# A change to a kernel

A Trainium2 kernel in raw Bass. Each change is traced through the code before it is run; then its result is given, and at the end why.

## The inputs

From the reference program:

~~~python
D_MODEL = 2048
BATCH = 1
SEQ = 512
DEPTH = 1
DEC_BATCH = 8
DEC_SEQ = 1
PAST_LEN = 1024
PAGE_SIZE = 128
N_HEADS = 16
HEAD_DIM = 64
ATTN_WIDTH = N_HEADS * HEAD_DIM
IDX_HEADS = 16
IDX_DIM = 64
TOPK_MAX = 256
POOL_WINDOWS = (2, 4, 8, 16)
POOL_GROUPS = 4
POOL_WIDTH = D_MODEL // 2
POOL_GROUP_WIDTH = POOL_WIDTH // POOL_GROUPS
POOL_STATE_LEN = 15
D_FF = 4 * D_MODEL
Q_BLOCK = 128
EPS = 1e-6
IN_WIDTHS = (ATTN_WIDTH, ATTN_WIDTH, ATTN_WIDTH, IDX_HEADS * IDX_DIM, IDX_DIM, IDX_HEADS, POOL_WIDTH, D_MODEL, D_MODEL)
N_IN = 3 * ATTN_WIDTH + IDX_HEADS * IDX_DIM + IDX_DIM + IDX_HEADS + POOL_WIDTH + 2 * D_MODEL
kernel_name = 'dsa_pool_gated_hybrid'
_drawn_inputs = setup_inputs
def setup_inputs(seed: int = 0) -> dict:
    key = jax.random.key(seed)
    ks = jax.random.split(key, 20)
    f32 = jnp.float32
    n_pages = PAST_LEN // PAGE_SIZE
    n_used = DEC_BATCH * n_pages
    n_pool = n_used + max(1, n_used // 4)
    def nrm(k, shape, scale):
        return jax.random.normal(k, shape, f32) * scale
    page_table = jax.random.permutation(ks[6], n_pool)[:n_used].reshape(DEC_BATCH, n_pages).astype(jnp.int32)
    return {
        'x_prompt': nrm(ks[0], (BATCH, SEQ, D_MODEL), 1.0),
        'x_sample': nrm(ks[1], (DEC_BATCH, DEC_SEQ, D_MODEL), 1.0),
        'cache_k': nrm(ks[2], (DEPTH, n_pool, PAGE_SIZE, N_HEADS, HEAD_DIM), 1.0),
        'cache_v': nrm(ks[3], (DEPTH, n_pool, PAGE_SIZE, N_HEADS, HEAD_DIM), 1.0),
        'cache_kidx': nrm(ks[4], (DEPTH, n_pool, PAGE_SIZE, IDX_DIM), 1.0),
        'state_pool': nrm(ks[5], (DEPTH, DEC_BATCH, POOL_STATE_LEN, POOL_WIDTH), 1.0),
        'page_table': page_table,
        'norm_mix_g': 1.0 + nrm(ks[7], (DEPTH, D_MODEL), 0.1),
        'w_in': nrm(ks[8], (DEPTH, D_MODEL, N_IN), D_MODEL ** -0.5),
        'b_gate': nrm(ks[9], (DEPTH, 2, D_MODEL), 0.1),
        'w_attn_out': nrm(ks[10], (DEPTH, ATTN_WIDTH, D_MODEL), ATTN_WIDTH ** -0.5),
        'w_pool_group': nrm(ks[11], (DEPTH, POOL_GROUPS, POOL_GROUP_WIDTH, POOL_GROUP_WIDTH), POOL_GROUP_WIDTH ** -0.5),
        'pool_scale': 1.0 + nrm(ks[12], (DEPTH, POOL_WIDTH), 0.1),
        'w_pool_out': nrm(ks[13], (DEPTH, POOL_WIDTH, D_MODEL), POOL_WIDTH ** -0.5),
        'w_out': nrm(ks[14], (DEPTH, D_MODEL, D_MODEL), D_MODEL ** -0.5),
        'norm_ffn_g': 1.0 + nrm(ks[15], (DEPTH, D_MODEL), 0.1),
        'w_up': nrm(ks[16], (DEPTH, D_MODEL, D_FF), D_MODEL ** -0.5),
        'w_down': nrm(ks[17], (DEPTH, D_FF, D_MODEL), D_FF ** -0.5),
        'norm_final_g': 1.0 + nrm(ks[18], (D_MODEL,), 0.1),
    }
def setup_inputs(seed=0):
    import zlib
    import numpy as np
    out = dict(_drawn_inputs(seed))
    spreads = {}
    factors = {'b_gate': 2.983}
    for name, (base, spread) in spreads.items():
        noise = np.random.default_rng([zlib.crc32(name.encode()), seed]).standard_normal(out[name].shape)
        drawn = base * np.exp(spread * noise) if base else spread * noise
        out[name] = __import__('jax').numpy.asarray(drawn.astype(out[name].dtype))
    for name, factor in factors.items():
        out[name] = (out[name] * factor).astype(out[name].dtype)
    return out
~~~

## The kernel

This version passes the check below. Parts that the changes do not touch are left out, as marked.

~~~python
from contextlib import ExitStack
import concourse.bass as bass
from concourse import mybir
F32 = mybir.dt.float32
F32R = mybir.dt.float32r
I32 = mybir.dt.int32
U32 = mybir.dt.uint32
ALU = mybir.AluOpType
ACT = mybir.ActivationFunctionType
AX = mybir.AxisListType
P = 128
D = 2048
SEQ = 512
NB = 8
PAST = 1024
PAGE = 128
NPG = PAST // PAGE
NPOOL = 80
NH = 16
HD = 64
AW = NH * HD
NJ = AW // P
PW = 1024
NSTATE = 15
FF = 4 * D
EPS = 1e-6
KD = D // P
HC = SEQ // 2 + NB // 2
HP = SEQ // 2
TOPK_P = min(256, SEQ // 4)
TOPK_S = min(256, (PAST + 1) // 4)
OFF_Q, OFF_K, OFF_V, OFF_QI = 0, AW, 2 * AW, 3 * AW
OFF_KI = 4 * AW
OFF_WI = OFF_KI + HD
OFF_U = OFF_WI + NH
OFF_G = OFF_U + PW
NEG = -1e30
TAKEN = -3e38
N_X = 0
N_U = 1
N_QI = N_U + PW // 256
N_GA = N_QI + AW // 256
GA_PAIRS = 8
N_QKV = N_GA + GA_PAIRS
QKV_IT = AW // 256
N_GB = N_QKV + 4 * QKV_IT
GB_PAIRS = 2 * D // 256 - GA_PAIRS - QKV_IT
N_C = N_GB + GB_PAIRS
C_PAIRS = D // 256
N_D = N_C + C_PAIRS
D_PAIRS = D // 256
N_E = N_D + D_PAIRS
FFG = 1024
E_GROUPS = FF // FFG
UP_PAIRS = FFG // 256
DN_PAIRS = D // 512
E_PAIRS = UP_PAIRS + DN_PAIRS
GATES_A, GATES_Q, GATES_B = 0, GA_PAIRS, GA_PAIRS + QKV_IT
def program(nc, x_prompt, x_sample, cache_k, cache_v, cache_kidx, state_pool, page_table, norm_mix_g, w_in,
# ... lines 60 to 63 left out
    def sem(name):
        return ctx.enter_context(nc.semaphore(name))
# ... lines 66 to 69 left out
    SM = R2 + 66560
    def at(name, shape, dt, off):
        return nc.alloc_sbuf_tensor_at(name, shape, dt, offset=base + off)
    raw = at("raw", [P, 2, 4096], F32, 0)
# ... lines 74 to 95 left out
    mgh = at("mgh", [P, KD, 2, HC], F32R, R2)
    mgl = at("mgl", [P, KD, 2, HC], F32R, R2 + 33280)
# ... lines 98 to 105 left out
    BOFF = [0, 128, 384, 768]
# ... lines 107 to 117 left out
    rS = at("rS", [P, 512], F32, R2C + 13312)
    w128 = at("w128", [P, NB, NH], F32, R2C + 15360)
    SC = at("SC", [P, 2, NB, 4], F32, R2C + 15872)
    wd = at("wd", [NH, NB, NH], F32, R2C + 16128)
    snt = at("snt", [NB, NH, NB], F32, R2C + 16640)
    kin = at("kin", [P, 4, HD], F32, SM + 5472)
    qT = at("qT", [P, 2, SEQ], F32, R2C + 5120)
    kT = at("kT", [P, 2, SEQ], F32, R2C + 9216)
    vT = at("vT", [P, SEQ], F32, R2C + 13312)
    vn = at("vn", [P, 2, 4, P], F32, R2C + 15360)
    pr = at("pr", [P, 2, SEQ], F32, R2C + 19456)
    pT = at("pT", [P, 2, SEQ], F32, R2C + 23552)
    on = at("on", [P, 4, P], F32, R2C + 27648)
    kn = at("kn", [P, 4, P], F32, R2C + 29696)
    kv = at("kv", [P, 4, AW], F32, R2C)
    qb = at("qb", [P, 2, AW], F32, R2C + 16384)
    prod = at("prod", [P, AW], F32, R2C + 24576)
    vN = at("vN", [NB, AW], F32, R2C + 28672)
    ident = at("ident", [P, P], F32, SM)
    ones = at("ones", [P, P], F32, SM + 512)
    vecT = at("vecT", [P, 72], F32, SM + 1024)
    gst = at("gst", [P, 2, 2, HC], F32, SM + 1312)
    scS = at("scS", [NB, PAST + 1], F32, SM + 5472)
    gab = at("gab", [P, 2, 2, 2, HC], F32, SM + 1312)
    Sall = at("Sall", [P, 2, P], F32, SM + 5472)
    pS = at("pS", [P, 257], F32, SM + 6496)
    pTs = at("pTs", [P, 2, P], F32, SM + 7552)
    vec = at("vec", [72, P], F32, SM + 5472)
    uNs = at("uNs", [NB, PW], F32, R2C + 19648)
    uNp = gst[0:NSTATE].rearrange("p s f c -> p (s f c)")[:, 0:PW]
    off = SM + 9632
    def small(name, shape, dt=F32):
        nonlocal off
        n = 4
        for s in shape[1:]:
            n *= s
        t = at(name, shape, dt, off)
        off += (n + 31) // 32 * 32
        assert off <= SM + 14170, off
        return t
    uS = small("uS", [P, NJ, NB])
    qS = small("qS", [P, NJ, NB])
    kS = small("kS", [P, NJ, NB])
    vS = small("vS", [P, NJ, NB])
    ws = small("ws", [P, NJ, NB])
    utail = small("utail", [P, NJ, NSTATE])
    qiB = small("qiB", [P, 2, NJ, NB])
    wN = small("wN", [P, 4, NH])
    kiS = small("kiS", [P, NB])
    wS = small("wS", [NH, NB])
    wNS = small("wNS", [NB, NH])
    kiNs = small("kiNs", [NB, HD])
    ss = small("ss", [P, 8])
    rstd = small("rstd", [P, 8])
    rms = small("rms", [P, 8])
    eps = small("eps", [P, 1])
    m8 = small("m8", [P, 8])
    held = small("held", [1, 16])
    dheld = small("dheld", [1, 16])
    i8 = small("i8", [NB, 8], U32)
    tabI = small("tabI", [NB, NPG], I32)
    tabF = small("tabF", [NB, NPG])
    dlt = small("dlt", [NB, NPG])
    tabG = small("tabG", [P, NB], I32)
    gidF = small("gidF", [P, NB])
    gidI = small("gidI", [P, NB], U32)
    pmI = small("pmI", [P, 1], I32)
    pmF = small("pmF", [P, 1])
    rowsI = small("rowsI", [P, 2 * NB], U32)
    kbT = small("kbT", [P, 2, NB])
    nbias = small("nbias", [NB, 2])
    sn = small("sn", [NB, NH])
    pn = small("pn", [NB, NH])
    pd = small("pd", [NB, NB, NH])
    nm = small("nm", [P, 2])
    rs = small("rs", [P, 4])
    rinv = small("rinv", [P, 4])
    idxf = at("idxf", [NB, TOPK_S], F32, R2C + 32256)
    rowf = at("rowf", [NB, TOPK_S], F32, SM + 8576)
    posf = at("posf", [NB, 2, TOPK_S], F32, R2C + 5120)
    PP = ctx.enter_context(nc.psum_tensor("PP", [P, 2, 2, 512], F32))
    AB = ctx.enter_context(nc.psum_tensor("AB", [P, 4, 512], F32))
    g_dram = nc.dram_tensor("gates_scratch", [4 * KD // 2, P, 2 * HC], F32, kind="Internal").ap()
    q_dram = nc.dram_tensor("q_scratch", [NB, AW], F32, kind="Internal").ap()
    sn_dram = nc.dram_tensor("snew_scratch", [NB, NH], F32, kind="Internal").ap()
    pn_dram = nc.dram_tensor("pnew_scratch", [NB, NH], F32, kind="Internal").ap()
    win = w_in[0].rearrange("(k p) n -> p k n", p=P)
    wao = w_attn_out[0].rearrange("(k p) n -> p k n", p=P)
    wpo = w_pool_out[0].rearrange("(k p) n -> p k n", p=P)
    wo = w_out[0].rearrange("(k p) n -> p k n", p=P)
    wup = w_up[0].rearrange("(k p) n -> p k n", p=P)
    wdn = w_down[0].rearrange("(k p) n -> p k n", p=P)
    xpr = x_prompt[0].rearrange("(t p) d -> p t d", p=P)
    xsm = x_sample.rearrange("(f b) o d -> b f (o d)", f=2)
    kout = k_prompt[0, 0].rearrange("(t p) h d -> p t (h d)", p=P)
    vout = v_prompt[0, 0].rearrange("(t p) h d -> p t (h d)", p=P)
    kiout = kidx_prompt[0, 0].rearrange("(t p) d -> p t d", p=P)
    kc_rows = cache_k[0].rearrange("g o h d -> (g o) (h d)")
    vc_rows = cache_v[0].rearrange("g o h d -> (g o) (h d)")
    kic_rows = cache_kidx[0].rearrange("g (r o) d -> (g r) (o d)", o=8)
    st_in = state_pool[0]
    raw_in = [sem("raw_in0"), sem("raw_in1")]
    hi_done = sem("hi_done")
    lo_done = sem("lo_done")
    pe_halves = sem("pe_halves")
    drained = [sem("drained0"), sem("drained1")]
    s_vec = sem("vec_in")
    s_x = [sem(f"x_in{t}") for t in range(5)]
# ... lines 226 to 279 left out
    s_ko = sem("k_rows_stored")
    s_vo = sem("v_rows_stored")
    s_qst = sem("q_rows_stored")
    s_qb = [sem("q_broadcast0"), sem("q_broadcast1")]
    s_qbu = sem("q_broadcast_used")
    s_kv = [sem(f"cache_rows_in{i}") for i in range(4)]
    s_kvu = sem("cache_k_rows_used")
    s_vvu = sem("cache_v_rows_used")
    s_snn = sem("new_scores_ready")
    s_sno = sem("new_scores_stored")
    s_sni = sem("new_scores_in")
    s_sall = sem("sample_scores_ready")
    s_st1 = sem("sample_scores_transposed")
    s_smx = sem("sample_maximum_ready")
    s_sex = sem("sample_probabilities_ready")
    s_spn = sem("sample_probabilities_normalized")
    s_pno = sem("new_probabilities_stored")
    s_pni = sem("new_probabilities_in")
    s_st2 = sem("sample_probabilities_transposed")
    s_spt = sem("sample_probabilities_drained")
    s_so = sem("sample_outputs_ready")
    s_att = sem("sample_outputs_drained")
    s_ch = sem("merge_input_high")
    s_cl = sem("merge_input_low")
    s_gin = [sem("gates_a_in"), sem("gates_b_in")]
    s_m = sem("merged_ready")
    s_mh = sem("merged_high")
    s_ml = sem("merged_low")
    s_xr = [sem("x_residual_in0"), sem("x_residual_in1")]
    s_xrt = sem("x_residual_transposed")
    s_xrd = sem("x_residual_drained")
    s_h = sem("h_written")
    s_hsq = sem("h_squared")
    s_hss = sem("h_squares_summed")
    s_z2 = sem("z2_ready")
    s_z2h = sem("z2_high")
    s_z2l = sem("z2_low")
    s_ru = sem("ffn_relu")
    s_rq = sem("ffn_squared")
    s_fh = sem("ffn_high")
    s_fl = sem("ffn_low")
    s_hd = sem("h_updated")
    s_gf = sem("final_gain_in")
    s_hs = sem("sample_columns_copied")
    s_yt = sem("y_transposed")
    s_yd = sem("y_drained")
    s_yss = sem("y_squares_summed")
    s_yn = sem("y_normalized")
    s_yo = [sem("y_stored0"), sem("y_stored1")]
# ... lines 329 to 337 left out
        def __init__(self, eng, s):
            self.eng, self.s, self.n, self.it, self.per = eng, s, 0, None, 0
        def mark(self, ins):
            ins.then_inc(self.s, 1)
            self.n += 1
        def wait(self):
            self.eng.wait_ge(self.s, self.n if self.it is None else self.it * self.per + self.n)
        def then(self, ins):
            self.mark(ins)
            self.wait()
        def enter(self, it, per):
            self.it, self.per, self.start = it, per, self.n
        def leave(self, times):
            assert self.n == self.start + self.per, (self.n - self.start, self.per)
            self.n = self.start + times * self.per
            self.it = None
    def wide(u_half):
        return lambda slot: raw[:, slot, :].rearrange("p (k c) -> p k c", k=KD)[:, :, 128 * u_half:128 * u_half + 128]
    def tall(u_half):
        return lambda slot: raw[:, slot, :].rearrange("p (k c) -> p k c", k=8)[:, :, 256 * u_half:256 * u_half + 256]
    def raw_unit(kind, u):
        return (wide if kind == "wide" else tall)(u % 2)((u // 2) % 2)
    def part(t, kind, u):
        return t[:, u % 2, :].rearrange("p (k c) -> p k c", k=KD if kind == "wide" else 8)
    STEPS = [(jj, i, hh) for jj in range(2) for i in range(4) for hh in range(2)]
# ... lines 363 to 381 left out
    DR_D = N_C + 2 * C_PAIRS
    DR_E = DR_D + D_PAIRS
    TIMELINE = qkv_timeline()
# ... lines 385 to 389 left out
    def _(sp):
# ... lines 391 to 403 left out
        def slot_free(n):
            sp.wait_ge(lo_done, n * 2 - 2)
        def load(n, par, dst, src):
            sp.dma_start(dst, src).then_inc(raw_in[par], 16)
        def wide_dst(par):
            return raw[:, par, :].rearrange("p (k c) -> p k c", k=KD)
        def tall_dst(par):
            return raw[:, par, :].rearrange("p (k c) -> p k c", k=8)
        load(0, 0, raw[:, 0, 0:KD * 80].rearrange("p (k c) -> p k c", k=KD), win[:, :, OFF_KI:OFF_KI + 80])
# ... lines 413 to 442 left out
        with sp.Fori(0, C_PAIRS // 2) as it:
            for k in range(2):
# ... lines 445 to 447 left out
                for f, w in enumerate((wao, wpo)):
                    sp.dma_start(tall_dst(par)[:, :, 256 * f:256 * f + 256],
                                 w[:, :, bass.ds(it * 512 + 256 * k, 256)]).then_inc(raw_in[par], 16)
        with sp.Fori(0, D_PAIRS // 2) as it:
            for k in range(2):
# ... lines 453 to 478 left out
    def landed(n):
        par = n % 2
        c = sum(2 if N_C <= m < N_C + C_PAIRS else 1 for m in range(par, n + 1, 2))
        return 16 * c
    @block.scalar
    def _(act):
        def split_high(u, kind="wide", it=None, per=0):
            n = u // 2
            due = landed(n)
            if it is None:
                act.wait_ge(raw_in[n % 2], due)
                if u >= 2:
                    act.wait_ge(pe_halves, 2 * (u - 1))
            else:
                act.wait_ge(raw_in[n % 2], it * (landed(n + per // 2) - due) + due)
                act.wait_ge(pe_halves, it * (2 * per) + 2 * (u - 1))
            act.activation(part(hi, kind, u), raw_unit(kind, u), ACT.Copy).then_inc(hi_done, 1)
        def rows(t):
            return t.rearrange("p f c -> p (f c)")
        holds = 0
        def hold():
            nonlocal holds
            act.copy(held[0:1, holds % 16:holds % 16 + 1], eps[0:1, :])
            holds += 1
        for t in range(4):
            act.wait_ge(s_x[t], 16)
            if t:
                act.wait_ge(s_ss, t)
            act.activation(AB[:, :, :], xt[:, t, :], ACT.Square, accum_out=ss[:, t:t + 1]).then_inc(s_ss, 1)
            act.wait_ge(s_ss, t + 1)
            if t == 0:
                act.wait_ge(s_eps, 1)
            act.activation(rms[:, t:t + 1], ss[:, t:t + 1], ACT.Sqrt, scale=1.0 / D, bias=eps[:, :]).then_inc(s_rms, 1)
        act.wait_ge(s_x[4], 16)
        for f in range(2):
            act.wait_ge(s_ss, 4 + f)
            act.activation(AB[0:4, :, :], xs[:, f, :], ACT.Square, accum_out=ss[0:4, 4 + f:5 + f]).then_inc(s_ss, 1)
            act.wait_ge(s_ss, 5 + f)
            act.activation(rms[0:4, 4 + f:5 + f], ss[0:4, 4 + f:5 + f], ACT.Sqrt, scale=1.0 / D, bias=eps[0:4, :])\
# ... lines 518 to 527 left out
        for m in range(KD):
            act.wait_ge(s_xT, m + 1)
            act.activation(zh[:, m, :, :], PP[:, m % 2, :, 0:HC], ACT.Copy, scale=vecT[:, m:m + 1]).then_inc(s_zh, 1)
        for u in range(2 * N_U, 2 * N_QI):
            split_high(u)
# ... lines 533 to 536 left out
        with act.Fori(0, 2) as it:
            for k in range(4):
                split_high(2 * N_QI + k, "wide", it, 4)
        act.wait_ge(drained[0], N_GA)
        act.wait_ge(drained[1], N_GA)
        act.dma_start(qiB[HD:P, 0, :, :], qiB[0:HD, 0, :, :]).then_inc(s_qib, 16)
        act.dma_start(qiB[0:HD, 1, :, :], qiB[HD:P, 1, :, :]).then_inc(s_qib, 16)
# ... lines 544 to 553 left out
        for b in range(NB):
            act.wait_ge(s_kgt, b + 1)
            if b >= 2:
                act.wait_ge(s_ssc, b - 1)
            act.activation(kT2[:, b % 2, :], AB[:, 2, :], ACT.Copy).then_inc(s_kgd, 1)
        act.wait_ge(s_uo, 32)
        def gate(u, slot, stored, bias_ap, dst, it=None, per=0):
# ... lines 561 to 566 left out
            act.activation(gst[:, slot, :, :], PP[:, u % 2, :, 0:HC], ACT.Sigmoid, bias=bias_ap)\
                .then_inc(drained[u % 2], 1)
            if it is None:
                act.wait_ge(drained[u % 2], u // 2 + 1)
            else:
                act.wait_ge(drained[u % 2], it * (per // 2) + (u // 2 + 1))
            act.dma_start(dst, rows(gst[:, slot, :, :])).then_inc(s_gout[slot], 16)
        with act.Fori(0, GA_PAIRS // 2) as it:
            for k in range(4):
                split_high(2 * N_GA + k + 1, "wide", it, 4)
                gate(2 * N_GA + k, k % 2, it * 32 + 16 * (k // 2), vecT[:, bass.ds(it * 4 + (32 + k), 1)],
                     g_dram[it * 4 + k], it, 4)
        with act.Fori(0, QKV_IT) as it:
            for t, kind, x in TIMELINE:
                if kind == "unit" and x[1] == 1:
                    split_high(2 * N_QKV + x[0] + 1, "wide", it, 8)
                elif kind == "drain" and x[0] >= 6:
                    s = x[0] - 6
                    gate(2 * N_QKV + x[0], s, it * 16 + 16 * GA_PAIRS,
                         vecT[:, bass.ds(it * 2 + (32 + 2 * GATES_Q + s), 1)],
                         g_dram[it * 2 + (2 * GATES_Q + s)], it, 8)
                elif kind == "turn":
                    jj, i, hh = STEPS[x]
                    act.wait_ge(s_mx, it * 16 + (x + 1))
                    act.activation(pr[:, x % 2, 0:P * (i + 1)], pr[:, x % 2, 0:P * (i + 1)], ACT.Exp, scale=-1.0,
                                   bias=nm[:, x % 2:x % 2 + 1], accum_out=rs[:, x % 4:x % 4 + 1]).then_inc(s_ex, 1)
                elif kind == "knat":
                    act.wait_ge(s_a3d, it * A3_PER + (A3_AT[(kind, x)] + 1))
                    act.dma_start(kout[:, :, bass.ds(it * 256 + P * x, P)], kn[:, :, :]).then_inc(s_ko, 16)
                elif kind == "vnat":
                    act.wait_ge(s_a3d, it * A3_PER + (A3_AT[(kind, x)] + 1))
                    act.dma_start(vout[:, :, bass.ds(it * 256 + P * x, P)], vn[:, x, :, :]).then_inc(s_vo, 16)
        for m in range(2 * GB_PAIRS):
            u = 2 * N_GB + m
            split_high(u + 1, "wide" if m < 2 * GB_PAIRS - 1 else "tall")
            gate(u, m % 2, 16 * (GA_PAIRS + QKV_IT + m // 2), vecT[:, 32 + 2 * GATES_B + m:33 + 2 * GATES_B + m],
                 g_dram[2 * GATES_B + m])
            if m == 4:
                act.wait_ge(s_smx, 1)
                act.activation(pS[:, :], pS[:, :], ACT.Exp, scale=HD ** -0.5, bias=nm[:, 0:1],
                               accum_out=rs[:, 0:1]).then_inc(s_sex, 1)
        act.wait_ge(pe_halves, 4 * N_C)
        act.wait_ge(s_att, 2)
        for j in range(NJ):
            act.activation(ath[:, j, :, :], attnT[:, j, :, :], ACT.Copy).then_inc(s_ch, 1)
        for j in range(NJ):
            act.activation(plh[:, j, :, :], poolT[:, j, :, :], ACT.Copy).then_inc(s_ch, 1)
        def load_gates(c):
            for f in range(2):
                act.dma_start(gab[:, f, :, :, :].rearrange("p m f c -> p m (f c)"),
                              g_dram[bass.ds(c * 2 + KD * f, 2)].rearrange("m p c -> p m c")).then_inc(s_gin[f], 16)
        act.wait_ge(s_gout[0], 16 * KD)
        act.wait_ge(s_gout[1], 16 * KD)
        load_gates(0)
        def merge(k, it, last=False):
            u = 2 * N_C + k
            if isinstance(it, int):
                split_high(u + 4 * it + 1, "wide" if last else "tall")
            else:
                split_high(u + 1, "tall", it, 4)
            if k % 2 == 1:
                for e in range(2):
                    act.wait_ge(s_m, it * 4 + (k - 1 + e + 1))
                    hold()
                    act.activation(mgh[:, it * 4 + (k - 1 + e), :, :], gab[:, 0, e, :, :], ACT.Copy).then_inc(s_mh, 1)
                if not last:
                    act.wait_ge(s_ml, it * 4 + (k + 1))
                    load_gates(it * 2 + (k // 2 + 1))
        with act.Fori(0, C_PAIRS // 2 - 1) as it:
            for k in range(4):
                merge(k, it)
        for k in range(4):
            merge(k, C_PAIRS // 2 - 1, last=(k == 3))
        def residual_in(m, s):
            act.dma_start(xres[:, s, :, :], xpr[:, :, bass.ds(m * P, P)]).then_inc(s_xr[s], 16)
            act.dma_start(xress[:, s, :, :], xsm[:, :, bass.ds(m * P, P)]).then_inc(s_xr[s], 16)
        def residual(k, it, last):
            act.wait_ge(s_xrt, it * 4 + (k + 1))
            hold()
            act.activation(h[:, it * 4 + k, :, :], AB[:, 0:2, 0:HC], ACT.Copy).then_inc(s_xrd, 1)
            if not last:
                residual_in(it * 4 + (k + 2), k % 2)
            if isinstance(it, int):
                split_high(2 * N_D + 4 * it + k + 1)
                act.wait_ge(drained[k % 2], DR_D + 2 * it + k // 2 + 1)
            else:
                split_high(2 * N_D + k + 1, "wide", it, 4)
                act.wait_ge(drained[k % 2], it * 2 + (DR_D + k // 2 + 1))
            hold()
            act.activation(sq[:, k % 2, :, :], h[:, it * 4 + k, :, :], ACT.Square).then_inc(s_hsq, 1)
        act.wait_ge(pe_halves, 4 * N_D)
        residual_in(0, 0)
        residual_in(1, 1)
        with act.Fori(0, KD // 4 - 1) as it:
            for k in range(4):
                residual(k, it, False)
        for k in range(4):
            residual(k, KD // 4 - 1, k >= 2)
        act.wait_ge(s_hss, 1)
        act.activation(rmsb[:, :, :], AB[:, 2:4, 0:HC], ACT.Sqrt, scale=1.0 / D, bias=eps[:, :]).then_inc(s_rms, 1)
        for m in range(KD):
            act.wait_ge(s_z2, m + 1)
            act.activation(z2h[:, m, :, :], z2[:, m % 2, :, :], ACT.Copy).then_inc(s_z2h, 1)
        def group(it, last):
            for c in range(2 * E_PAIRS):
                v = c + 1
                if not (last and v == 2 * E_PAIRS):
                    kind = "tall" if 2 * UP_PAIRS <= v < 2 * E_PAIRS else "wide"
                    if last:
                        split_high(2 * N_E + 2 * E_PAIRS * it + v, kind)
                    else:
                        split_high(2 * N_E + v, kind, it, 2 * E_PAIRS)
                if c < 2 * UP_PAIRS:
                    act.wait_ge(pe_halves, it * (4 * E_PAIRS) + 2 * (2 * N_E + c + 1))
                    act.activation(gab[:, 0, c % 2, :, :], PP[:, c % 2, :, 0:HC], ACT.Relu)\
                        .then_inc(drained[c % 2], 1)
                    act.wait_ge(s_rq, it * NJ + (c + 1))
                    act.activation(fh[:, c, :, :], gab[:, 1, c % 2, :, :], ACT.Copy).then_inc(s_fh, 1)
        with act.Fori(0, E_GROUPS - 1) as it:
            group(it, False)
        group(E_GROUPS - 1, True)
        for t in range(5):
            np_ = P if t < 4 else NB
            act.wait_ge(s_yd, t + 1)
            act.activation(ysq[0:np_, :], yrow[0:np_, t % 2, :], ACT.Square, accum_out=ss[0:np_, t:t + 1])\
                .then_inc(s_yss, 1)
            act.wait_ge(s_yss, t + 1)
# ... lines 694 to 701 left out
        def split_low(u, kind="wide", it=None, per=0):
            pool.wait_ge(hi_done, u + 1 if it is None else it * per + (u + 1))
            pool.tensor_tensor(part(lo, kind, u), raw_unit(kind, u), part(hi, kind, u).bitcast(F32), ALU.subtract)\
                .then_inc(lo_done, 1)
# ... lines 706 to 731 left out
                ins = pool.tensor_tensor(part(lo, "wide", u)[:, :, a:b], rx[:, :, src],
                                         part(hi, "wide", u)[:, :, a:b].bitcast(F32), ALU.subtract)
# ... lines 734 to 738 left out
        def causal(i):
            v = blk_bias[i][:, P * i:P * i + P]
            pool.affine_select(out=v, in_=v, compare_op=ALU.is_ge, fill=NEG, base=0, pattern=[[-1, P]],
                               channel_multiplier=1).then_inc(s_msk, 1)
# ... lines 743 to 745 left out
        def gather_ki(b):
            if b >= 2:
                pool.wait_ge(s_kgt, b - 1)
            pool.indirect_dma_start(out=kg[:, b % 2, :], out_offset=None, in_=kic_rows,
                                    in_offset=bass.IndirectOffsetOnAxis(ap=gidI[:, b:b + 1], axis=0))\
                .then_inc(s_kg[b % 2], 16)
# ... lines 752 to 769 left out
        def gather_kv(g):
            if g >= 4:
                if g - 4 < 16:
                    pool.wait_ge(s_kvu, g - 3)
                else:
                    pool.wait_ge(s_vvu, (g - 20) // 2 + 1)
            q = g % 16
            pool.indirect_dma_start(out=kv[:, g % 4, :], out_offset=None, in_=kc_rows if g < 16 else vc_rows,
                                    in_offset=bass.IndirectOffsetOnAxis(
                                        ap=rowsI[:, (q % 2) * NB + q // 2:(q % 2) * NB + q // 2 + 1], axis=0))\
                .then_inc(s_kv[g % 4], 16)
        def load_qb(b):
            if b >= 2:
                pool.wait_ge(s_kvu, 2 * (b - 1))
            pool.dma_start(qb[:, b % 2, :], q_dram[b:b + 1, :].to_broadcast([P, AW])).then_inc(s_qb[b % 2], 16)
# ... lines 785 to 843 left out
    def _(dve):
        order = Order(dve, v_ord)
        then = order.then
        def halves(t):
            return t.rearrange("p (f c) -> p f c", f=2)
        dve.memset(eps[:, :], EPS).then_inc(s_eps, 1)
        for t in range(6):
            dve.wait_ge(s_rms, t + 1)
            s, q = (slice(0, P), t) if t < 4 else (slice(0, 4), t)
            row = xt[:, t, :] if t < 4 else xs[:, t - 4, :]
            then(dve.reciprocal(rstd[s, q:q + 1], rms[s, q:q + 1]))
            dve.tensor_scalar(row, row, rstd[s, q:q + 1], None, ALU.mult).then_inc(s_xn, 1)
        dve.wait_ge(s_vecT, 1)
        dve.tensor_copy(vecT[:, :], PP[:, 1, 1, 0:72]).then_inc(s_vecd, 1)
        dve.wait_ge(s_vecd, 1)
        for m in range(KD):
# ... lines 860 to 881 left out
        dve.tensor_copy(halves(kiT[:, :]), PP[:, 0, :, 0:HP])
        dve.tensor_copy(kiS[:, :].rearrange("p (f c) -> p f c", f=2), PP[:, 0, :, HP:HC]).then_inc(drained[0], 1)
        dve.wait_ge(pe_halves, 4)
        sc = (NH ** -0.5) * (HD ** -0.5)
        dve.tensor_scalar(halves(wiT[:, :]), PP[0:NH, 1, :, 0:HP], sc, None, ALU.mult)
        dve.tensor_scalar(wS[:, :].rearrange("p (f c) -> p f c", f=2), PP[0:NH, 1, :, HP:HC], sc, None, ALU.mult)\
            .then_inc(drained[1], 1)
        def ki_natural():
            dve.wait_ge(s_nt, 1)
            dve.tensor_copy(kin[:, :, :], AB[:, 0, 0:256].rearrange("p (t d) -> p t d", t=4))
            dve.tensor_copy(kiNs[:, :], AB[0:NB, 0, 256:320])
            dve.tensor_copy(wN[:, :, :], AB[:, 0, 320:384].rearrange("p (t d) -> p t d", t=4))
            dve.tensor_copy(wNS[:, :], AB[0:NB, 0, 384:400]).then_inc(s_nd, 1)
        def group_out(g):
            dve.wait_ge(s_grp, g + 1)
            for e in range(2):
                ins = dve.tensor_scalar(poolT[:, 2 * g + e, :, :], AB[:, 2 * e:2 * e + 2, 0:HC],
                                        vecT[:, 64 + 2 * g + e:65 + 2 * g + e], None, ALU.mult)
            ins.then_inc(s_grpd, 1)
        ki_natural()
        for j in range(NJ):
# ... lines 903 to 906 left out
            dve.tensor_copy(uS[:, j, :].rearrange("p (f c) -> p f c", f=2), PP[:, u % 2, :, HP:HC])\
                .then_inc(drained[u % 2], 1)
            dve.wait_ge(drained[u % 2], u // 2 + 1)
            order.mark(dve.tensor_copy(utail[:, j, :], ub[:, 0, 528 - NSTATE:528]))
            cur = 0
# ... lines 912 to 926 left out
        with dve.Fori(0, 2) as it:
            for k in range(4):
# ... lines 929 to 933 left out
                dve.tensor_copy(qiB[HD:P, 1, it * 4 + k, :].rearrange("p (f c) -> p f c", f=2),
                                PP[HD:P, u % 2, :, HP:HC]).then_inc(drained[u % 2], 1)
        group_out(3)
        dve.wait_ge(s_nt, 2)
# ... lines 938 to 956 left out
        for r in range(2):
# ... lines 958 to 960 left out
            dve.tensor_reduce(SC[:, r, :, :].rearrange("p b c -> p (b c)"),
                              rS[:, :].rearrange("p (n h) -> p n h", h=NH), AX.X, ALU.add).then_inc(s_ssr, 1)
            dve.wait_ge(s_ssr, r + 1)
        dve.wait_ge(s_sst, 1)
# ... lines 965 to 972 left out
        then(dve.tensor_tensor(sn[:, :], sn[:, :], wNS[:, :], ALU.mult))
        dve.tensor_reduce(scS[:, PAST:PAST + 1], sn[:, :], AX.X, ALU.add).then_inc(s_ssd, 1)
        dve.wait_ge(s_ssd, 1)
        for i in range(1, 4):
# ... lines 977 to 1003 left out
        with dve.Fori(0, QKV_IT) as it:
            order.enter(it, 16)
            for t, kind, x in TIMELINE:
                if kind == "drain" and x[0] < 6:
# ... lines 1008 to 1011 left out
                    dve.tensor_copy(few[:, it * 2 + jj, :].rearrange("p (f c) -> p f c", f=2),
                                    PP[:, u % 2, :, HP:HC]).then_inc(drained[u % 2], 1)
                elif kind in ("knat", "vnat"):
                    dve.wait_ge(s_ko if kind == "knat" else s_vo, it * 32 + 16 * x)
# ... lines 1016 to 1054 left out
        then(dve.tensor_reduce(sn[:, :], prod[0:NB, :].rearrange("p (h d) -> p h d", d=HD), AX.X, ALU.add))
        dve.tensor_scalar(sn[:, :], sn[:, :], nbias[:, 1:2], None, ALU.add).then_inc(s_snn, 1)
        for g in range(2 * NB):
            b, f = g // 2, g % 2
# ... lines 1059 to 1062 left out
            then(dve.tensor_reduce(Sall[:, f, NH * b:NH * b + NH], prod[:, :].rearrange("p (h d) -> p h d", d=HD),
                                   AX.X, ALU.add))
        for f in range(2):
            v = Sall[:, f, :].rearrange("p (b h) -> p b h", b=NB)
            dve.tensor_tensor(v, v, kbT[:, f, :].unsqueeze(2).to_broadcast([P, NB, NH]), ALU.add)\
                .then_inc(s_sall, 1)
        dve.wait_ge(s_st1, 1)
# ... lines 1070 to 1072 left out
        dve.tensor_scalar(nm[:, 0:1], nm[:, 1:2], -(HD ** -0.5), None, ALU.mult).then_inc(s_smx, 1)
        dve.wait_ge(s_sex, 1)
        then(dve.reciprocal(rinv[:, 0:1], rs[:, 0:1]))
        dve.tensor_scalar(pS[:, :], pS[:, :], rinv[:, 0:1], None, ALU.mult).then_inc(s_spn, 1)
        dve.wait_ge(s_st2, 1)
        dve.tensor_copy(pTs[:, :, :], AB[:, 0, 0:256].rearrange("p (f c) -> p f c", f=2)).then_inc(s_spt, 1)
        dve.wait_ge(s_pni, 16)
        dve.tensor_tensor(pd[:, :, :], ident[0:NB, 0:NB].unsqueeze(2).to_broadcast([NB, NB, NH]),
                          pn[:, :].unsqueeze(1).to_broadcast([NB, NB, NH]), ALU.mult).then_inc(s_spt, 1)
        dve.wait_ge(s_vvu, NB)
        for e in range(2):
            src = AB[HD * e:HD * e + HD, 3, 0:P].rearrange("p (f b j e) -> p e f j b", f=2, b=4, j=NJ)
            for f in range(2):
                ins = dve.tensor_copy(attnT[HD * e:HD * e + HD, :, f, HP:HC], src[:, e, f])
            ins.then_inc(s_att, 1)
        for j in range(2 * NJ):
            full, high, low = (attnT, ath, atl) if j < NJ else (poolT, plh, pll)
            dve.wait_ge(s_ch, j + 1)
            dve.tensor_tensor(low[:, j % NJ, :, :], full[:, j % NJ, :, :], high[:, j % NJ, :, :].bitcast(F32),
                              ALU.subtract).then_inc(s_cl, 1)
        with dve.Fori(0, C_PAIRS // 2) as it:
            for kk in range(2):
                for f in range(2):
                    u = 2 * N_C + 2 * kk + f
                    dve.wait_ge(s_gin[f], it * 32 + 16 * (kk + 1))
                    for e in range(2):
                        dve.wait_ge(pe_halves, it * 8 + (2 * u + 1 + e))
                        dve.tensor_tensor(gab[:, f, e, :, :], PP[:, e, :, 0:HC], gab[:, f, e, :, :], ALU.mult)\
                            .then_inc(drained[e], 1)
                for e in range(2):
                    dve.wait_ge(drained[e], it * 4 + (N_C + 2 * kk + 2))
                    dve.tensor_tensor(gab[:, 0, e, :, :], gab[:, 0, e, :, :], gab[:, 1, e, :, :],
                                      ALU.add).then_inc(s_m, 1)
                for e in range(2):
                    dve.wait_ge(s_mh, it * 4 + (2 * kk + e + 1))
                    dve.tensor_tensor(mgl[:, it * 4 + (2 * kk + e), :, :], gab[:, 0, e, :, :],
                                      mgh[:, it * 4 + (2 * kk + e), :, :].bitcast(F32), ALU.subtract)\
                        .then_inc(s_ml, 1)
        dve.wait_ge(pe_halves, 4 * N_D)
        then(dve.memset(ssum[:, :, :], 0.0))
        with dve.Fori(0, KD // 4) as it:
            for k in range(4):
                dve.wait_ge(s_xrd, it * 4 + (k + 1))
                dve.wait_ge(pe_halves, it * 8 + 2 * (2 * N_D + k + 1))
                hm = h[:, it * 4 + k, :, :]
                dve.tensor_tensor(hm, PP[:, k % 2, :, 0:HC], hm, ALU.add).then_inc(drained[k % 2], 1)
                dve.wait_ge(s_hsq, it * 4 + (k + 1))
                dve.tensor_tensor(ssum[:, :, :], ssum[:, :, :], sq[:, k % 2, :, :], ALU.add).then_inc(s_ssum, 1)
                dve.wait_ge(s_ssum, it * 4 + (k + 1))
        dve.wait_ge(s_rms, 7)
        then(dve.reciprocal(rstdb[:, :, :], rmsb[:, :, :]))
        for m in range(KD + 1):
            if m < KD:
                dve.scalar_tensor_tensor(out=z2[:, m % 2, :, :], in0=h[:, m, :, :], scalar=vecT[:, 16 + m:17 + m],
                                         in1=rstdb[:, :, :], op0=ALU.mult, op1=ALU.mult).then_inc(s_z2, 1)
            if m:
                dve.wait_ge(s_z2h, m)
                dve.tensor_tensor(z2l[:, m - 1, :, :], z2[:, (m - 1) % 2, :, :],
                                  z2h[:, m - 1, :, :].bitcast(F32), ALU.subtract).then_inc(s_z2l, 1)
                dve.wait_ge(s_z2l, m)
        with dve.Fori(0, E_GROUPS) as it:
            for c in range(2 * UP_PAIRS):
                dve.wait_ge(drained[c % 2], it * (UP_PAIRS + 2 * DN_PAIRS) + (DR_E + c // 2 + 1))
                dve.tensor_tensor(gab[:, 1, c % 2, :, :], gab[:, 0, c % 2, :, :], gab[:, 0, c % 2, :, :], ALU.mult)\
                    .then_inc(s_rq, 1)
                dve.wait_ge(s_fh, it * NJ + (c + 1))
                dve.tensor_tensor(fl[:, c, :, :], gab[:, 1, c % 2, :, :], fh[:, c, :, :].bitcast(F32),
                                  ALU.subtract).then_inc(s_fl, 1)
                dve.wait_ge(s_fl, it * NJ + (c + 1))
            for c in range(2 * DN_PAIRS):
                u = 2 * N_E + 2 * UP_PAIRS + c
                for e in range(2):
                    hm = h[:, 2 * c + e, :, :]
                    dve.wait_ge(pe_halves, it * (4 * E_PAIRS) + (2 * u + 1 + e))
                    dve.tensor_tensor(hm, PP[:, e, :, 0:HC], hm, ALU.add).then_inc(drained[e], 1)
            last = UP_PAIRS + 2 * DN_PAIRS
            for e in range(2):
                dve.wait_ge(drained[e], it * last + (DR_E + last))
        dve.tensor_copy(hS[:, :, :].rearrange("p m (f c) -> p m f c", f=2), h[:, :, :, HP:HC]).then_inc(s_hs, 1)
        for t in range(5):
# ... lines 1153 to 1165 left out
    def _(pe):
        def at_(it, a, b):
            return b if it is None else it * a + b
        def unit(u, kind, moving, tiles_before, it=None, per=0, dper=0, hooks=None, ready=None):
# ... lines 1170 to 1172 left out
            for e in range(cols):
                slot = u % 2 if kind == "wide" else e
                nb = tiles_before[slot] if kind == "wide" else tiles_before[slot]
                if it is not None or nb:
                    pe.wait_ge(drained[slot], at_(it, dper, nb))
                for k in range(nk):
                    if ready:
# ... lines 1180 to 1189 left out
        def z(k):
            return zh[:, k], zl[:, k]
        def before(u):
            return [(u + 1) // 2, u // 2]
        pe.wait_ge(s_const, 1)
        pe.wait_ge(s_vec, 64)
        pe.transpose(PP[:, 1, 1, 0:72], vec[:, :], ident[0:72, 0:72]).then_inc(s_vecT, 1)
        pe.wait_ge(s_xn, 6)
        for m in range(KD):
# ... lines 1199 to 1215 left out
        def z_ready(k):
            pe.wait_ge(s_zl, k + 1)
# ... lines 1218 to 1220 left out
        def naturals_ki():
            pe.wait_ge(drained[0], 1)
            pe.wait_ge(drained[1], 1)
            for t in range(4):
                pe.transpose(AB[:, 0, HD * t:HD * t + HD], kiT[0:HD, P * t:P * t + P], ident[0:HD, 0:HD])
                pe.transpose(AB[:, 0, 320 + NH * t:320 + NH * t + NH], wiT[:, P * t:P * t + P], ident[0:NH, 0:NH])
            pe.transpose(AB[0:NB, 0, 256:320], kiS[0:HD, :], ident[0:HD, 0:HD])
            pe.transpose(AB[0:NB, 0, 384:400], wS[:, :], ident[0:NH, 0:NH]).then_inc(s_nt, 1)
# ... lines 1229 to 1254 left out
        mm.then_inc(s_nt, 1)
        pe.wait_ge(drained[0], N_GA)
        pe.wait_ge(drained[1], N_GA)
        pe.wait_ge(s_nd, 2)
        for c in range(48):
# ... lines 1260 to 1263 left out
            pe.matmul(AB[:, c % 2, 0:P * (i + 1)], qiT[r:r + HD, hd // 2, P * i:P * i + P],
                      kiT[r:r + HD, 0:P * (i + 1)], start=True, stop=True).then_inc(s_isc, 1)
        pe.wait_ge(s_wbc, 1)
        pe.matmul(AB[:, 3, 0:NB * NH], ones[0:NH, :], wd[:, :, :].rearrange("p b h -> p (b h)"), start=True,
                  stop=True).then_inc(s_wbd, 1)
        pe.wait_ge(s_irl, 48)
        pe.wait_ge(s_qib, 32)
        def turn_ki(b):
            pe.wait_ge(s_kg[b % 2], 16 * (b // 2 + 1))
            if b:
                pe.wait_ge(s_kgd, b)
            for c in range(4):
                mm = pe.transpose(AB[:, 2, P * c:P * c + P], kg[:, b % 2, P * c:P * c + P], ident[:, :])
            mm.then_inc(s_kgt, 1)
# ... lines 1278 to 1293 left out
        pe.matmul(AB[0:NB, 0, 0:P], kiS[0:HD, :], qiB[0:HD, :, :, :].rearrange("p r j b -> p (r j b)"), start=True,
                  stop=True).then_inc(s_sst, 1)
        with pe.Fori(0, GA_PAIRS // 2) as it:
            for k in range(4):
# ... lines 1298 to 1300 left out
        with pe.Fori(0, QKV_IT) as it:
            def a3_turn(kind, x):
                pe.wait_ge(s_a3d, it * A3_PER + A3_AT[(kind, x)])
            def side(kind, x):
                if kind == "knat":
                    a3_turn(kind, x)
                    pe.wait_ge(drained[x % 2], it * 4 + ((2 * N_QKV + 2 + x) // 2 + 1))
                    for t in range(4):
                        mm = pe.transpose(AB[:, 3, P * t:P * t + P], kT[:, x, P * t:P * t + P], ident[:, :])
                    mm.then_inc(s_a3, 1)
                elif kind == "vnat":
                    a3_turn(kind, x)
                    pe.wait_ge(drained[x % 2], it * 4 + ((2 * N_QKV + 4 + x) // 2 + 1))
                    for t in range(4):
                        mm = pe.transpose(AB[:, 3, P * t:P * t + P], vT[:, P * t:P * t + P], ident[:, :])
                    mm.then_inc(s_a3, 1)
                elif kind == "score":
# ... lines 1318 to 1320 left out
                    pe.matmul(AB[:, x % 2, 0:P * (i + 1)], qT[r:r + HD, jj, P * i:P * i + P],
                              kT[r:r + HD, jj, 0:P * (i + 1)], start=True, stop=True).then_inc(s_sc, 1)
                elif kind == "turn":
                    jj, i, hh = STEPS[x]
# ... lines 1325 to 1352 left out
        def rows_turn():
            for f in range(2):
                pe.transpose(AB[:, 0, NB * f:NB * f + NB], rowf[:, P * f:P * f + P], ident[0:NB, 0:NB])
                mm = pe.transpose(AB[:, 0, 2 * NB + NB * f:2 * NB + NB * f + NB], idxf[:, P * f:P * f + P],
                                  ident[0:NB, 0:NB])
            mm.then_inc(s_rowT, 1)
        def natural(src, n):
            pe.wait_ge(s_a3d, QKV_IT * A3_PER)
            pe.wait_ge(s_nd, n - 1)
            for j in range(NJ):
                mm = pe.transpose(AB[0:NB, 2 + j // 4, P * (j % 4):P * (j % 4) + P], src[:, j, :], ident[:, :])
            mm.then_inc(s_nt, 1)
        def turn_scores():
            pe.wait_ge(s_sall, 2)
            pe.wait_ge(s_rowd, 1)
            for f in range(2):
                mm = pe.transpose(AB[:, 0, P * f:P * f + P], Sall[:, f, :], ident[:, :])
            mm.then_inc(s_st1, 1)
        def turn_probs():
            pe.wait_ge(s_spn, 1)
            for f in range(2):
                mm = pe.transpose(AB[:, 0, P * f:P * f + P], pS[:, P * f:P * f + P], ident[:, :])
            mm.then_inc(s_st2, 1)
# ... lines 1376 to 1396 left out
        def merge_in(f):
            high, low = ((ath, atl), (plh, pll))[f]
            return lambda k: (high[:, k], low[:, k])
        with pe.Fori(0, C_PAIRS // 2) as it:
            for k in range(4):
                def ready(c, k=k):
                    pe.wait_ge(s_cl, c + 1 + (NJ if k % 2 else 0))
                unit(2 * N_C + k, "tall", merge_in(k % 2), [N_C + k, N_C + k], it, 4, 4,
                     ready=ready if k < 2 else None)
        def residual(it, k):
            def go():
                pe.wait_ge(s_xr[k % 2], it * 64 + 32 * (k // 2 + 1))
                if k == 0:
                    pe.wait_ge(s_xrd, it * 4)
                else:
                    pe.wait_ge(s_xrd, it * 4 + k)
                for t in range(4):
                    pe.transpose(AB[:, t // 2, P * (t % 2):P * (t % 2) + P], xres[:, k % 2, t, :], ident[:, :])
                for f in range(2):
                    mm = pe.transpose(AB[:, f, HP:HC], xress[:, k % 2, f, :], ident[0:4, 0:4])
                mm.then_inc(s_xrt, 1)
            return go
# ... lines 1419 to 1421 left out
                def ready(c):
                    if c >= KD - 2:
                        pe.wait_ge(s_ml, c + 1)
# ... lines 1425 to 1430 left out
        per = UP_PAIRS + 2 * DN_PAIRS
        with pe.Fori(0, E_GROUPS) as it:
            for c in range(2 * UP_PAIRS):
                def ready(k):
                    pe.wait_ge(s_z2l, k + 1)
# ... lines 1436 to 1438 left out
                def ready(k):
                    pe.wait_ge(s_fl, it * NJ + (k + 1))
# ... lines 1441 to 1443 left out
        for e in range(2):
            pe.wait_ge(drained[e], DR_E + E_GROUPS * per)
        for t in range(5):
            bank = PP if t % 2 == 0 else AB
# ... lines 1448 to 1457 left out
_INS = ['x_prompt', 'x_sample', 'cache_k', 'cache_v', 'cache_kidx', 'state_pool', 'page_table', 'norm_mix_g', 'w_in',
        'b_gate', 'w_attn_out', 'w_pool_group', 'pool_scale', 'w_pool_out', 'w_out', 'norm_ffn_g', 'w_up', 'w_down',
        'norm_final_g']
_OUTS = [(1, SEQ, D), (NB, 1, D), (1, 1, SEQ, NH, HD), (1, 1, SEQ, NH, HD), (1, 1, SEQ, HD), (1, 1, NSTATE, PW),
         (1, NB, 1, NH, HD), (1, NB, 1, NH, HD), (1, NB, 1, HD), (1, NB, NSTATE, PW)]
def kernel(**inputs):
# ... lines 1464 to 1469 left out
    for name in _INS:
        a = _np.ascontiguousarray(inputs[name])
        arrays[f"in_{name}_dram"] = a
        args.append(nc.dram_tensor(f"in_{name}_dram", a.shape, _mybir.dt.from_np(a.dtype), kind="ExternalInput").ap())
    for i, shape in enumerate(_OUTS):
        args.append(nc.dram_tensor(f"out_{i}_dram", shape, _mybir.dt.float32, kind="ExternalOutput").ap())
# ... lines 1476 to 1479 left out
~~~

## The check

Each version is built for the chip and then run in the instruction-level simulator with its race detector on. The run must end, and the outputs must be finite and agree with the reference within bounds. A version can fail by a data race, a semaphore race, a deadlock, NaN or inf, wrong values, a read of memory that it has not written, or a refusal by the build. The simulator fills memory that was never written with NaN and refuses most reads of bytes that still belong to an earlier tile.

## Change 1, to the kernel above

~~~diff
--- before.py
+++ after.py
@@ -139,13 +139,16 @@
     gst = at("gst", [P, 2, 2, HC], F32, SM + 1312)
     scS = at("scS", [NB, PAST + 1], F32, SM + 5472)
     gab = at("gab", [P, 2, 2, 2, HC], F32, SM + 1312)
+    gax = at("gax", [P, 2, 2, HC], F32, SM + 9632)
+    ga = (gab[:, 0], gax)
+    gb = gab[:, 1]
     Sall = at("Sall", [P, 2, P], F32, SM + 5472)
     pS = at("pS", [P, 257], F32, SM + 6496)
     pTs = at("pTs", [P, 2, P], F32, SM + 7552)
     vec = at("vec", [72, P], F32, SM + 5472)
     uNs = at("uNs", [NB, PW], F32, R2C + 19648)
     uNp = gst[0:NSTATE].rearrange("p s f c -> p (s f c)")[:, 0:PW]
-    off = SM + 9632
+    off, top = SM + 9632, SM + 9632 + 4160
     def small(name, shape, dt=F32):
         nonlocal off
         n = 4
@@ -153,7 +156,7 @@
             n *= s
         t = at(name, shape, dt, off)
         off += (n + 31) // 32 * 32
-        assert off <= SM + 14170, off
+        assert off <= top, off
         return t
     uS = small("uS", [P, NJ, NB])
     qS = small("qS", [P, NJ, NB])
@@ -167,13 +170,7 @@
     wS = small("wS", [NH, NB])
     wNS = small("wNS", [NB, NH])
     kiNs = small("kiNs", [NB, HD])
-    ss = small("ss", [P, 8])
-    rstd = small("rstd", [P, 8])
-    rms = small("rms", [P, 8])
-    eps = small("eps", [P, 1])
     m8 = small("m8", [P, 8])
-    held = small("held", [1, 16])
-    dheld = small("dheld", [1, 16])
     i8 = small("i8", [NB, 8], U32)
     tabI = small("tabI", [NB, NPG], I32)
     tabF = small("tabF", [NB, NPG])
@@ -192,6 +189,13 @@
     nm = small("nm", [P, 2])
     rs = small("rs", [P, 4])
     rinv = small("rinv", [P, 4])
+    off, top = top, SM + 14170
+    ss = small("ss", [P, 8])
+    rstd = small("rstd", [P, 8])
+    rms = small("rms", [P, 8])
+    eps = small("eps", [P, 1])
+    held = small("held", [1, 16])
+    dheld = small("dheld", [1, 16])
     idxf = at("idxf", [NB, TOPK_S], F32, R2C + 32256)
     rowf = at("rowf", [NB, TOPK_S], F32, SM + 8576)
     posf = at("posf", [NB, 2, TOPK_S], F32, R2C + 5120)
@@ -301,7 +305,8 @@
     s_att = sem("sample_outputs_drained")
     s_ch = sem("merge_input_high")
     s_cl = sem("merge_input_low")
-    s_gin = [sem("gates_a_in"), sem("gates_b_in")]
+    s_ga = [sem("gates_a_in0"), sem("gates_a_in1")]
+    s_gb = sem("gates_b_in")
     s_m = sem("merged_ready")
     s_mh = sem("merged_high")
     s_ml = sem("merged_low")
@@ -611,47 +616,54 @@
             act.activation(ath[:, j, :, :], attnT[:, j, :, :], ACT.Copy).then_inc(s_ch, 1)
         for j in range(NJ):
             act.activation(plh[:, j, :, :], poolT[:, j, :, :], ACT.Copy).then_inc(s_ch, 1)
-        def load_gates(c):
-            for f in range(2):
-                act.dma_start(gab[:, f, :, :, :].rearrange("p m f c -> p m (f c)"),
-                              g_dram[bass.ds(c * 2 + KD * f, 2)].rearrange("m p c -> p m c")).then_inc(s_gin[f], 16)
+        def load_gates_a(c, par):
+            act.dma_start(ga[par].rearrange("p m f c -> p m (f c)"),
+                          g_dram[bass.ds(c * 2, 2)].rearrange("m p c -> p m c")).then_inc(s_ga[par], 16)
+        def load_gates_b(c):
+            act.dma_start(gb.rearrange("p m f c -> p m (f c)"),
+                          g_dram[bass.ds(c * 2 + KD, 2)].rearrange("m p c -> p m c")).then_inc(s_gb, 16)
         act.wait_ge(s_gout[0], 16 * KD)
         act.wait_ge(s_gout[1], 16 * KD)
-        load_gates(0)
-        def merge(k, it, last=False):
+        load_gates_a(0, 0)
+        load_gates_b(0)
+        load_gates_a(1, 1)
+        def merge(k, it, more=2, last=False):
             u = 2 * N_C + k
             if isinstance(it, int):
                 split_high(u + 4 * it + 1, "wide" if last else "tall")
             else:
                 split_high(u + 1, "tall", it, 4)
             if k % 2 == 1:
+                if more:
+                    act.wait_ge(s_m, it * 4 + (k + 1))
+                    load_gates_b(it * 2 + (k // 2 + 1))
                 for e in range(2):
                     act.wait_ge(s_m, it * 4 + (k - 1 + e + 1))
                     hold()
-                    act.activation(mgh[:, it * 4 + (k - 1 + e), :, :], gab[:, 0, e, :, :], ACT.Copy).then_inc(s_mh, 1)
-                if not last:
+                    act.activation(mgh[:, it * 4 + (k - 1 + e), :, :], ga[k // 2][:, e, :, :], ACT.Copy)\
+                        .then_inc(s_mh, 1)
+                if more == 2:
                     act.wait_ge(s_ml, it * 4 + (k + 1))
-                    load_gates(it * 2 + (k // 2 + 1))
+                    load_gates_a(it * 2 + (k // 2 + 2), k // 2)
         with act.Fori(0, C_PAIRS // 2 - 1) as it:
             for k in range(4):
                 merge(k, it)
         for k in range(4):
-            merge(k, C_PAIRS // 2 - 1, last=(k == 3))
+            merge(k, C_PAIRS // 2 - 1, more=1 if k < 2 else 0, last=(k == 3))
         def residual_in(m, s):
             act.dma_start(xres[:, s, :, :], xpr[:, :, bass.ds(m * P, P)]).then_inc(s_xr[s], 16)
             act.dma_start(xress[:, s, :, :], xsm[:, :, bass.ds(m * P, P)]).then_inc(s_xr[s], 16)
         def residual(k, it, last):
+            if isinstance(it, int):
+                split_high(2 * N_D + 4 * it + k + 1)
+            else:
+                split_high(2 * N_D + k + 1, "wide", it, 4)
             act.wait_ge(s_xrt, it * 4 + (k + 1))
             hold()
             act.activation(h[:, it * 4 + k, :, :], AB[:, 0:2, 0:HC], ACT.Copy).then_inc(s_xrd, 1)
             if not last:
                 residual_in(it * 4 + (k + 2), k % 2)
-            if isinstance(it, int):
-                split_high(2 * N_D + 4 * it + k + 1)
-                act.wait_ge(drained[k % 2], DR_D + 2 * it + k // 2 + 1)
-            else:
-                split_high(2 * N_D + k + 1, "wide", it, 4)
-                act.wait_ge(drained[k % 2], it * 2 + (DR_D + k // 2 + 1))
+            act.wait_ge(drained[k % 2], it * 2 + (DR_D + k // 2 + 1))
             hold()
             act.activation(sq[:, k % 2, :, :], h[:, it * 4 + k, :, :], ACT.Square).then_inc(s_hsq, 1)
         act.wait_ge(pe_halves, 4 * N_D)
@@ -1094,18 +1106,19 @@
             for kk in range(2):
                 for f in range(2):
                     u = 2 * N_C + 2 * kk + f
-                    dve.wait_ge(s_gin[f], it * 32 + 16 * (kk + 1))
+                    g = gb if f else ga[kk]
+                    dve.wait_ge(s_gb if f else s_ga[kk], it * 32 + 16 * (kk + 1) if f else it * 16 + 16)
                     for e in range(2):
                         dve.wait_ge(pe_halves, it * 8 + (2 * u + 1 + e))
-                        dve.tensor_tensor(gab[:, f, e, :, :], PP[:, e, :, 0:HC], gab[:, f, e, :, :], ALU.mult)\
+                        dve.tensor_tensor(g[:, e, :, :], PP[:, e, :, 0:HC], g[:, e, :, :], ALU.mult)\
                             .then_inc(drained[e], 1)
                 for e in range(2):
                     dve.wait_ge(drained[e], it * 4 + (N_C + 2 * kk + 2))
-                    dve.tensor_tensor(gab[:, 0, e, :, :], gab[:, 0, e, :, :], gab[:, 1, e, :, :],
-                                      ALU.add).then_inc(s_m, 1)
+                    dve.tensor_tensor(ga[kk][:, e, :, :], ga[kk][:, e, :, :], gb[:, e, :, :], ALU.add)\
+                        .then_inc(s_m, 1)
                 for e in range(2):
                     dve.wait_ge(s_mh, it * 4 + (2 * kk + e + 1))
-                    dve.tensor_tensor(mgl[:, it * 4 + (2 * kk + e), :, :], gab[:, 0, e, :, :],
+                    dve.tensor_tensor(mgl[:, it * 4 + (2 * kk + e), :, :], ga[kk][:, e, :, :],
                                       mgh[:, it * 4 + (2 * kk + e), :, :].bitcast(F32), ALU.subtract)\
                         .then_inc(s_ml, 1)
         dve.wait_ge(pe_halves, 4 * N_D)
~~~

### Trace

1. The hunks, in order.
 - Allocation: `gax` [P,2,2,260] at SM+9632; `ga = (gab[:, 0], gax)`; `gb = gab[:, 1]`.
 - `off, top` bounds `small`; `ss`, `rstd`, `rms`, `eps`, `held`, `dheld` move to a second run starting at `top`.
 - `s_gin` becomes `s_ga[0..1]` and `s_gb`.
 - Activation queue: `load_gates` splits into an A load (by parity) and a B load; `merge` gains `more`.
 - `residual`: `split_high` moves ahead of the `s_xrt` wait, and the two `drained` waits become one.
 - Vector: the merge loop uses `ga[kk]`, `gb` and the new semaphores.

2. Space. HC = 260, so `gab` takes 8320 bytes, SM+1312 to SM+9632; its second half starts at SM+5472. `gax` takes 4160 bytes, SM+9632 to SM+13792.
 First run of smalls: five of 256 give 1280; `utail` 480 makes 1760; `qiB` 512, 2272; `wN` 256, 2528; `kiS`, `wS`, 2592; `wNS` 64, 2656; `kiNs` 256, 2912. `m8` to `gidI` are eight of 32, 3168; `pmI`, `pmF`, 3232; `rowsI`, `kbT`, 3360; `nbias`, 3392; `sn`, `pn`, 3520; `pd` 512, 4032; `nm`, `rs`, `rinv`, 4128. The assertion bound is 4160, so it holds.
 Second run: 4 × 32 + 2 × 64 = 256, ending at 4416 against 14170 − 9632 = 4538. It holds. `nonlocal off` still sees the reassigned `off`, and `top` is a closure read.

3. Does anything in the second run get overwritten by `gax`? `eps`, `held`, `ss`, `rstd` and `rms` are used after the merge (`hold()`, the final norm), but they start at SM+13792, where `gax` ends. Closed.

4. Which smalls under `gax` could still be in use when `load_gates_a(1, 1)` is issued? That DMA follows `act.wait_ge(s_att, 2)` and the `s_gout` waits on the Activation queue.
 - Vector's `pd`, `pn`, `rinv`, `sn`, `m8` and `nbias` uses stand ahead of its `s_att` increments. The `pd` product increments `s_spt`, and Vector's `s_vvu` wait comes after the sample matmuls.
 - Activation's `nm` and `rs` use in Exp increments `s_sex`, which Vector awaits before `s_att`.
 - `rowsI` feeds gathers whose data the `s_kv` and `s_vvu` chain consumes.
 - `qiB` copies complete under `s_qib`, awaited by TensorE. `pn` arrives under `s_pni`, awaited.
 - `vecT`, read later by the z2 stage, lies at SM+1024, outside.
 - `kiNs` is the new-token indexer row. Its output store and the wait on it are in left-out lines, as is any store touching `utail`. No printed line shows an unfinished reader; this remains open.

5. A loads, by number. Initial loads are c = 0 into `ga[0]` and c = 1 into `ga[1]`. In trip `it`, k = 1 waits `s_ml ≥ it*4+2` and loads c = it*2+2 into parity 0; k = 3 waits `it*4+4` and loads it*2+3 into parity 1. Trips 0, 1, 2 load 2..7. The last four calls, with `it` = 3, have `more` 1,1,0,0, so no A load. Eight loads cover C_PAIRS = 8.
 Vector waits `s_ga[kk] ≥ it*16+16`: 16, 32, 48, 64, exactly one load per parity per trip. The next load into a parity is issued after `s_ml` of its previous pair, which Vector raises after waiting on the previous load, so two increments of one semaphore are never in flight together.

6. B loads. Initial c = 0. k = 1 waits `s_m ≥ it*4+2` and loads it*2+1; k = 3 waits `it*4+4` and loads it*2+2. Trips 0..2 reach c = 6; the last trip at k = 1 loads 7, and k = 3 has `more` 0. Vector waits `it*32+16*(kk+1)`: 16, 32 in trip 0 and 112, 128 in trip 3. Does the DMA overwrite `gb` while an add reads it? `s_m` rises twice per pair, on the two adds that read `gb`, so the second count means both are complete. The products into `gb` precede them through `drained`. Closed. The last DRAM index is 7*2+16 = 30, length 2 of 32.

7. Is an A buffer reloaded before its readers end? Activation reads `ga[k // 2]` for `mgh`, raising `s_mh`; Vector waits `s_mh`, reads `ga[kk]` for `mgl` and raises `s_ml`; the load waits both. The first loads follow the `s_gout` waits, so `gst`, which shares `ga[0]`, has been stored. `Sall`, `pS` and `pTs` under `gb` feed work ahead of `s_att`. Later ReLU writes of `gab[:, 0]` depend through TensorE on `s_ml`.

8. Could the earlier `s_m ≥ it*4+k+1` wait deadlock? Vector issues both adds before its first `s_mh` wait, and `split_high` for the next unit is issued before. The adds need only TensorE's units, `s_ga` and `s_gb`, all fed earlier. No cycle.

9. `residual` reorder. For k, `split_high` waits for `pe_halves` 2(2N_D+k), the end of unit k−1. Does unit k−1 need anything Activation now gives only later? `residual(it, k)` waits `s_xrd ≥ it*4+k`, given in Activation's step k−1, already past. Vector's drain of unit k−2 needs `s_xrd` and its predecessor's `s_hsq`, also past. Where `go` is hooked is left out, but printed counts give no cycle unless unit k−1 demanded transpose k's drain. The `drained` formula is the same for an integer `it`: DR_D + 2*it + k//2 + 1.

10. Operands. `gax` is used as `gax[:, e, :, :]` with SBUF legality like `gab`. `ga[1].rearrange` calls the method on the tensor itself where the other uses slice first. No printed line shows the allocation's return type refusing it. Multiplies have one PSUM input; the Trainium skill permits VectorE at most one tensor input from PSUM. Both SBUF inputs of the adds start at partition 0.

11. Weighing. The counts, liveness and bytes all close on printed lines. The riskiest new access is the `gax` load over the smalls, closed by `act.wait_ge(s_att, 2)` for the compute uses; only the hidden store of `kiNs` could race. A pass is the likelier forecast, with a data race next.

Verdict before the run: it passes the check (chance of passing: 70 in 100).

### Result

The version passed the check.

## Why change 1 passed

A near version failed with a data race:

~~~text
RaceCondition: Single-core race (core 0)
WRITE(gab2_116) without proper synchronization with prior op WRITE(gab_115) that updates gates_b_in0 to 16, but this WRITE only waited on gates_b_in0 >= 0. Both are SDMA packets (numbered per (queue, engine) ring, over the whole run, in the order their producers registered them): prior is packets on HWDGE queue of Activation (qActDynamicHW) engines 0,1,2,3,4,5,6,7,8,9,10,11,12,13,14,15 (#55 on engine 0); current is packets on HWDGE queue of Activation (qActDynamicHW) engines 0,1,2,3,4,5,6,7,8,9,10,11,12,13,14,15 (#56 on engine 0): same ring (engine 0), but no packet from #55 up to (not includi [cut]
[cut]
~~~

From that version to this one (the hunks that bear on the fault; 3 others are left out):

~~~diff
--- before.py
+++ after.py
@@ -140,6 +140,7 @@
     scS = at("scS", [NB, PAST + 1], F32, SM + 5472)
     gab = at("gab", [P, 2, 2, 2, HC], F32, SM + 1312)
-    gab2 = at("gab2", [P, 2, 2, 2, HC], F32, SM + 5472 + 96)
-    gabs = (gab, gab2)
+    gax = at("gax", [P, 2, 2, HC], F32, SM + 9632)
+    ga = (gab[:, 0], gax)
+    gb = gab[:, 1]
     Sall = at("Sall", [P, 2, P], F32, SM + 5472)
     pS = at("pS", [P, 257], F32, SM + 6496)
@@ -148,5 +149,5 @@
     uNs = at("uNs", [NB, PW], F32, R2C + 19648)
     uNp = gst[0:NSTATE].rearrange("p s f c -> p (s f c)")[:, 0:PW]
-    off, top = SM + 9632, SM + 5472 + 8320
+    off, top = SM + 9632, SM + 9632 + 4160
     def small(name, shape, dt=F32):
         nonlocal off
@@ -615,14 +617,16 @@
         for j in range(NJ):
             act.activation(plh[:, j, :, :], poolT[:, j, :, :], ACT.Copy).then_inc(s_ch, 1)
-        def load_gates(c, par):
-            for f in range(2):
-                act.dma_start(gabs[par][:, f, :, :, :].rearrange("p m f c -> p m (f c)"),
-                              g_dram[bass.ds(c * 2 + KD * f, 2)].rearrange("m p c -> p m c"))\
-                    .then_inc(s_gin[par][f], 16)
+        def load_gates_a(c, par):
+            act.dma_start(ga[par].rearrange("p m f c -> p m (f c)"),
+                          g_dram[bass.ds(c * 2, 2)].rearrange("m p c -> p m c")).then_inc(s_ga[par], 16)
+        def load_gates_b(c):
+            act.dma_start(gb.rearrange("p m f c -> p m (f c)"),
+                          g_dram[bass.ds(c * 2 + KD, 2)].rearrange("m p c -> p m c")).then_inc(s_gb, 16)
         act.wait_ge(s_gout[0], 16 * KD)
         act.wait_ge(s_gout[1], 16 * KD)
-        load_gates(0, 0)
-        load_gates(1, 1)
-        def merge(k, it, more=True, last=False):
+        load_gates_a(0, 0)
+        load_gates_b(0)
+        load_gates_a(1, 1)
+        def merge(k, it, more=2, last=False):
             u = 2 * N_C + k
             if isinstance(it, int):
~~~

The riskiest point is where the prefetched gate buffers lie. `gab` spans SM+1312 to SM+9632, with its second half from SM+5472. The new buffer is `gax = at("gax", [P, 2, 2, HC], F32, SM + 9632)`: it begins where `gab` ends and stops at SM+13792, where the second run of smalls begins (`off, top = top, SM + 14170`). So `ga[0]`, `gb` and `ga[1]` share no byte, and a load into one needs no order against a load into another.

The near version had `gab2 = at("gab2", [P, 2, 2, 2, HC], F32, SM + 5472 + 96)`, SM+5568 to SM+13888. It covered 4064 bytes of `gab`, inside the half that `load_gates(0, 0)` fills with the b gates. `load_gates(1, 1)` followed on the same queue without a wait. The message names exactly this: a write of `gab2` after a write of `gab` that raises `gates_b_in0` to 16, while the later write waited only for 0. Being on the same ring did not order them, by the message; the DMA skill page agrees that data descriptors carry no barrier.

With only one `gb`, its reload is held by `act.wait_ge(s_m, it * 4 + (k + 1))`, after both adds have read it.

The trace in hindsight. The forecast was right. Steps 2 and 3 hold the deciding placement: their bytes recount to SM+13792 for the end of `gax` and 4128 against 4160 for the first run of smalls. Steps 5, 6 and 7 recount as well: four loads per A parity with waits 16 to 64, eight B loads with waits 16 to 128. Step 11 goes too far in two sentences: it says that counts, liveness and bytes all close on printed lines, and that only the store of `kiNs` could race, though steps 4 and 9 rest in part on left-out lines and step 4 names `utail` too. Step 4 left open unfinished stores of smalls under `gax`, and step 9 the hook of `go`, both in left-out lines; the pass settles both for the simulator, as it does step 10's doubt about `gax.rearrange`. On a chip: not run.

To carry over. When a buffer is prefetched by a DMA without a wait behind another, compute both byte ranges: they must be disjoint, since one queue does not order the two writes, and a part whose last reader is a compute engine needs a wait or an explicit drain that covers that reader.
